# A change to a kernel

A Trainium2 kernel in raw Bass. Each change is traced through the code before it is run; then its result is given, and at the end why.

## The inputs

From the reference program:

~~~python
D_MODEL = 1024
BATCH = 1
SEQ = 1024
DEPTH = 1
DEC_BATCH = 1
DEC_SEQ = 32
PAST_LEN = 512
CHUNK = 64
D_PLE = 256
D_MIX = D_MODEL
D_A = D_MIX // 4
H_A = 4
GMLP_CHUNK = 128
D_B = D_MIX // 4
CONV_W = 3
D_C = D_MIX // 2
H_C = 4
DV_C = D_C // H_C
DK_C = DV_C // 2
GATE_RANK = 16
GATE_TAU = 16.0
D_FF = 2816
EPS = 1e-6
SPLIT_SIZES = (D_A, D_A, D_B, D_B, D_B, H_C * DK_C, H_C * DK_C, D_C, D_C, GATE_RANK)
P_TOT = sum(SPLIT_SIZES)
SPLIT_IDX = tuple(int(s) for s in np.cumsum(SPLIT_SIZES)[:-1])
kernel_name = "hybrid_streaming_gmlp_conv_gla_step"
_drawn_inputs = setup_inputs
def setup_inputs(seed: int = 0) -> dict:
    key = jax.random.key(seed)
    ks = jax.random.split(key, 32)
    def nrm(k, shape, scale=1.0):
        return jax.random.normal(k, shape, jnp.float32) * scale
    def gain(k, shape):
        return 1.0 + 0.05 * jax.random.normal(k, shape, jnp.float32)
    return {
        "x_prompt": nrm(ks[0], (BATCH, SEQ, D_MODEL)),
        "x_sample": nrm(ks[1], (DEC_BATCH, DEC_SEQ, D_MODEL)),
        "p_prompt": nrm(ks[2], (DEPTH, BATCH, SEQ, D_PLE)),
        "p_sample": nrm(ks[3], (DEPTH, DEC_BATCH, DEC_SEQ, D_PLE)),
        "state_conv": nrm(ks[4], (DEPTH, DEC_BATCH, CONV_W - 1, D_B)),
        "state_gla": nrm(ks[5], (DEPTH, DEC_BATCH, H_C, DK_C, DV_C), 0.5),
        "norm_ffn1": gain(ks[6], (DEPTH, D_MODEL)),
        "w_ffn1_gate": nrm(ks[7], (DEPTH, D_MODEL, D_FF), D_MODEL ** -0.5),
        "w_ffn1_up": nrm(ks[8], (DEPTH, D_MODEL, D_FF), D_MODEL ** -0.5),
        "w_ffn1_down": nrm(ks[9], (DEPTH, D_FF, D_MODEL), D_FF ** -0.5),
        "norm_mix": gain(ks[10], (DEPTH, D_MODEL)),
        "w_in": nrm(ks[11], (DEPTH, D_MODEL, P_TOT), D_MODEL ** -0.5),
        "w_s": nrm(ks[12], (DEPTH, H_A, GMLP_CHUNK, GMLP_CHUNK), GMLP_CHUNK ** -0.5),
        "b_s": 1.0 + 0.01 * jax.random.normal(ks[13], (DEPTH, H_A, GMLP_CHUNK), jnp.float32),
        "conv_w": nrm(ks[14], (DEPTH, CONV_W, D_B), CONV_W ** -0.5),
        "w_gate2": nrm(ks[15], (DEPTH, GATE_RANK, H_C * DK_C), GATE_RANK ** -0.5),
        "b_gate2": nrm(ks[16], (DEPTH, H_C * DK_C), 0.1),
        "gla_norm": gain(ks[17], (DEPTH, D_C)),
        "w_o": nrm(ks[18], (DEPTH, D_MIX, D_MODEL), D_MIX ** -0.5),
        "norm_ffn2": gain(ks[19], (DEPTH, D_MODEL)),
        "w_ffn2_gate": nrm(ks[20], (DEPTH, D_MODEL, D_FF), D_MODEL ** -0.5),
        "w_ffn2_up": nrm(ks[21], (DEPTH, D_MODEL, D_FF), D_MODEL ** -0.5),
        "w_ffn2_down": nrm(ks[22], (DEPTH, D_FF, D_MODEL), D_FF ** -0.5),
        "norm_ple": gain(ks[23], (DEPTH, D_MODEL)),
        "w_ple_gate": nrm(ks[24], (DEPTH, D_MODEL, D_MODEL), D_MODEL ** -0.5),
        "w_ple_proj": nrm(ks[25], (DEPTH, D_PLE, D_MODEL), D_PLE ** -0.5),
        "final_norm": gain(ks[26], (D_MODEL,)),
    }
def setup_inputs(seed=0):
    import zlib
    import numpy as np
    out = dict(_drawn_inputs(seed))
    spreads = {}
    factors = {'b_s': 8.0, 'gla_norm': 3.966, 'norm_ffn2': 3.879, 'norm_ple': 8.0}
    for name, (base, spread) in spreads.items():
        noise = np.random.default_rng([zlib.crc32(name.encode()), seed]).standard_normal(out[name].shape)
        drawn = base * np.exp(spread * noise) if base else spread * noise
        out[name] = __import__('jax').numpy.asarray(drawn.astype(out[name].dtype))
    for name, factor in factors.items():
        out[name] = (out[name] * factor).astype(out[name].dtype)
    return out
~~~

## The kernel

This version passes the check below. Parts that the changes do not touch are left out, as marked.

~~~python
from contextlib import ExitStack
import concourse.bass as bass
from concourse import mybir
P = 128
F32 = mybir.dt.float32
F32R = mybir.dt.float32r
ALU = mybir.AluOpType
ACT = mybir.ActivationFunctionType
def hybrid_trunk(nc, a, o):
    (y_prompt, y_sample, conv_prompt, gla_prompt, conv_sample, gla_sample, v_sample) = o
    depth, batch, seq, d_ple = a["p_prompt"].shape
    _, dec_batch, dec, d = a["x_sample"].shape[0:1] + a["x_sample"].shape[0:1] + a["x_sample"].shape[1:]
    assert depth == 1 and batch == 1 and dec_batch == 1
    ff = a["w_ffn1_gate"].shape[2]
    T = seq + dec
    KT = d // P
    FT = ff // P
    NB = 3
    TB = T // NB
    assert TB * NB == T and TB <= 512 and FT % 2 == 0
    NTILE = seq // P
    heads, dk, dv = a["state_gla"].shape[2:]
# ... lines 23 to 29 left out
    assert dec <= L and 2 * dk == P and dv == P and d_a == 2 * P
# ... lines 31 to 37 left out
    assert FT % 2 == 0 and KT % 2 == 0 and TQ * 4 == T and 2 * TQ == HT
# ... lines 39 to 46 left out
    assert UNITS % 2 == 0 and UP_UNITS % 2 == 0 and CHUNKS[-1][1] - CHUNKS[-1][0] < KP
    SET_A, SET_B = 0, 1
# ... lines 49 to 101 left out
    order = [(idx, m) for m in range(KP - 1) for idx in (0, 1, 2)]
    order += [(0, KP - 1)] + [(3, m) for m in range(KP)] + [(1, KP - 1), (2, KP - 1)]
    order += [(4, m) for m in range(KP)] + [(5, m) for m in range(KP)]
    for n, key in enumerate(order):
        X_OP_AT[1][key] = 5 * KP + 2 + n + 1
    for m in range(KP):
        X_OP_AT[1][6, m] = 11 * KP + 3
    def t3_at(f, m, late=False):
        if f == 0:
            return m + 1
        if m < KP - 1:
            return KP + (KP - 1) * late + m + 1
        return KP + 2 * (KP - 1) + late + 1
    ctx = ExitStack()
    with ctx:
        base = (nc.sbuf_base + 63) // 64 * 64
        top = [base]
        def at(name, shape, dt=F32, offset=None):
            n = 4
            for s in shape[1:]:
                n *= s
            if offset is None:
                offset = top[0]
                top[0] += (n + 31) // 32 * 32
            return nc.alloc_sbuf_tensor_at(name, shape, dt, offset=offset)
        ident = at("ident", [P, P])
        ones = at("ones", [P, P])
        rows = at("rows", [P, P])
        cols = at("cols", [P, 48])
        eps = at("eps", [P, 1])
# ... lines 132 to 137 stand in the diff
        late = x
        SLOT = 2 * KP * HT * 4
        OPS = top[0]
# ... lines 141 to 147 stand in the diff
        SLOT_OF = ((0, 1, 2, 3, 4, 5, 6), (4, 5, 6, 0, 2, 1, 3))
        HOLE = SLOT // 2 - HT * 4
        wpair = [at(f"wpair{b}", [P, KT, 2 * P], F32, STAGE + b * 2 * KT * P * 4) for b in range(2)]
        WOP = 2 * KP * P * 4
        wr_hi = [at(f"wr_hi{n}", [P, KP, P], F32R, RING + n * WOP) for n in range(NPROD)]
        wr_lo = [at(f"wr_lo{n}", [P, KP, P], F32R, RING + n * WOP + WOP // 2) for n in range(NPROD)]
        wr_raw = [at(f"wr_raw{n}", [P, KP, P], F32, RING + n * WOP + WOP // 2) for n in range(NPROD)]
        sr = at("sr", [P, 4, HT], F32, SPARE + P)
        hq = at("hq", [P, NPROD, HT], F32, x_at + KT // 2 * T * 4)
# ... lines 157 to 163 stand in the diff
        xin_s = at("xin_s", [P, d], F32, SPARE)
        x_scratch = at("x_scratch", [P, d], F32, SPARE + d * 4)
        assert NTILE * d * 4 <= 2 * SLOT and KP * T * 4 == SLOT
        xh = at("xh", [P, KT, T], F32R, OPS)
        xl = at("xl", [P, KT, T], F32R, OPS + 2 * SLOT)
        mix = at("mix", [P, 12, T], F32, OPS + 4 * SLOT)
        K_, KE, V_, VA, Q_ = 0, 2, 4, 8, 10
        top[0] = RING
        st_a = at("st_a", [P, 10, P])
        st_q = at("st_q", [P, heads, P])
        ke_n = at("ke_n", [P, 2, 2 * P])
        v_n = at("v_n", [P, D_C])
        a_t = at("a_t", [P, heads, P])
        va_n = at("va_n", [P, d_a])
        ws_t = at("ws_t", [P, heads, P])
        bias = at("bias", [P, NPAIR, P])
        s0 = at("s0", [P, NPAIR, P])
        s1 = at("s1", [P, NPAIR, P])
        s_in = at("s_in", [P, NPAIR, P])
        decay = at("decay", [P, NPAIR, 2 * NTILE + 1])
        w2 = at("w2", [P, 2 * P])
        ln = at("ln", [P, 16])
# ... lines 186 to 188 left out
        assert top[0] <= SPARE
# ... lines 190 to 195 left out
        assert RING + 6 * WOP + T * 4 <= SPARE + P
# ... lines 197 to 206 left out
        assert h32.manual_sbuf_range[1] <= OPS + 2 * SLOT + HOLE and top[0] <= OPS + 4 * SLOT
# ... lines 208 to 212 left out
        assert (NTILE + 1) * d_ple * 4 <= 3 * WOP and 2 * d * 4 <= 2 * WOP
        gl = mix[0:GL_ROWS, V_, :]
        gl_parts = at("gl_parts", [P, T], F32R, offset=st_a.manual_sbuf_range[0])[0:GL_ROWS]
        w2_parts = at("w2_parts", [P, 2 * P], F32R, offset=v_n.manual_sbuf_range[0])[0:GL_ROWS]
# ... lines 217 to 221 left out
        r_gate = at("r_gate", [P, T], offset=ke_n.manual_sbuf_range[0])
        assert ke_n.manual_sbuf_range[0] + T * 4 <= a_t.manual_sbuf_range[1] and 3 * ZW <= 4 * T
        ps = ctx.enter_context(nc.psum_tensor("ps", [P, 8, 512], F32))
        SETS = (0, 3)
# ... lines 226 to 259 left out
        ones_set = sem("ones_set")
# ... lines 261 to 277 left out
        inv_set = sem("inv_set")
# ... lines 279 to 333 left out
        oinv_set = sem("oinv_set")
# ... lines 335 to 410 left out
        r_sample = ps[:, SETS[SET_A], TB:TB + dec]
        r_sample_ffn = ps[:, 4, TB:TB + dec]
        def or_sample(h):
            return ps[:, SETS[g_r[1][0]], TB + h * dec:TB + (h + 1) * dec]
# ... lines 415 to 441 left out
        def rank_columns(b):
            return wst[b][:, :, 0:rank].unsqueeze(2).broadcast_to([P, KT, 3, rank])
# ... lines 444 to 463 left out
        assert n_rows <= 48
# ... lines 465 to 478 left out
        def _(sp):
# ... lines 480 to 572 left out
            for i, c in enumerate(tiles):
                load(u_va[0] + i, column_tile(a["w_in"], slice(c * P, c * P + P)))
                if i == 1:
# ... lines 576 to 582 left out
                    for h in range(heads):
                        sp.dma_start(bias[64 * (h % 2):64 * (h % 2) + 64, h // 2, :],
                                     a["b_s"][0, h:h + 1, :].broadcast_to([64, P])).then_inc(mix_in, 16)
# ... lines 586 to 622 left out
            for j in range(KT):
# ... lines 624 to 632 left out
                if j == 3:
                    sp.wait_ge(p_lo, NROUND)
                    sp.dma_start(g_final[:], a["final_norm"].rearrange("(o n) -> o n", o=1)
                                 .broadcast_to([P, d])).then_inc(gf_in, 16)
# ... lines 637 to 646 left out
        def _(pool):
# ... lines 648 to 653 left out
            def w_sums(u, i=0):
# ... lines 655 to 663 left out
                                   ).then_inc(s_sum, 1)
                pool.wait_ge(s_sum, nth(4, u, 1, i))
                pool.tensor_tensor(wr_raw[2][:, m], wr_raw[3][:, m], w_block(u, 1, 1, npair), ALU.subtract
                                   ).then_inc(s_sum, 1)
                if not first:
                    pool.wait_ge(prod, made(u - 1, 4, i))
                if u == UNITS:
                    pool.wait_ge(w_lo, u_wo[-1] + 1)
                pool.tensor_tensor(wr_raw[4][:, m], w_block(u, 1, 1, npair), w_block(u, 2, 1, npair),
                                   ALU.subtract).then_inc(s_sum, 1)
                if not first:
                    pool.wait_ge(prod, made(u - 1, 5, i))
                pool.wait_ge(s_sum, nth(4, u, 2, i))
                pool.tensor_tensor(wr_raw[5][:, m], w_block(u, 1, 2, npair), wr_raw[2][:, m], ALU.subtract
                                   ).then_inc(s_sum, 1)
            def ffn(f):
                u = UNITS * f
                if f == 0:
                    w_sums(u)
                w_sums(u + 1)
                with pool.Fori(0, PAIRS - 1) as i:
                    w_sums(u + 2, i)
                    w_sums(u + 3, i)
            pool.memset(ones[:], 1.0).then_inc(ones_set, 1)
# ... lines 688 to 693 stand in the diff
            pool.wait_ge(rs_cols, 1)
            pool.memset(reset[:], 1.0).then_inc(reset_set, 1)
            pool.wait_ge(reset_set, 1)
            pool.memset(reset[:].rearrange("p (b n) -> p b n", n=dec)[:, 0:T // dec:L // dec, 0:1], 0.0
                        ).then_inc(reset_set, 1)
            for m, big in ((keep_hi, 3e38), (keep_lo, -3e38)):
                pool.memset(m[:], big).then_inc(mask_set, 1)
            pool.wait_ge(mask_set, 2)
            for m in (keep_hi, keep_lo):
                pool.memset(m[0:L, L:P], 0.0).then_inc(mask_set, 1)
            pool.wait_ge(mask_set, 4)
            for m in (keep_hi, keep_lo):
                pool.affine_select(out=m[:], in_=m[:], compare_op=ALU.is_ge, fill=0.0, base=0,
                                   pattern=[[1, P]], channel_multiplier=-1).then_inc(mask_set, 1)
            pool.wait_ge(ws_landed, 16)
            pool.memset(ws_in[0:L, :, L:P], 0.0).then_inc(ws_masked, 1)
            pool.memset(ke_n[:], 0.0).then_inc(zeroed, 1)
            pool.memset(s0[:], 0.0).then_inc(zeroed, 1)
            for c in range(NPAIR):
                pool.wait_ge(e_pos, c + 1)
                pool.tensor_copy(decay[:, c, 0:2 * NTILE], mix[:, Q_ + c, L - 1:seq:L])
                pool.tensor_copy(decay[:, c, 2 * NTILE:2 * NTILE + 1], mix[:, Q_ + c, T - 1:T]
                                 ).then_inc(decay_set, 1)
# ... lines 717 to 774 left out
        def _(act):
            def split_hi(n, width=P):
# ... lines 777 to 783 left out
                if width == rank:
                    act.activation(rank_parts(b, 0), rank_columns(b), ACT.Copy).then_inc(w_hi, 1)
                else:
                    act.activation(wh[b][:], staged(n)[:], ACT.Copy).then_inc(w_hi, 1)
# ... lines 788 to 794 left out
            def x_copy(t):
                act.wait_ge(xt_full, t + 1)
                act.activation(x[:, :, rows_of(t)], x_ps(t)[:, :, 0:rows_of(t).stop - t * P], ACT.Copy
                               ).then_inc(xt_act, 1)
            def x_hi(norm, j):
                act.activation(xh_of(norm, j), x[:, j, :], ACT.Copy, scale=gain(norm, j)).then_inc(xg_hi, 1)
# ... lines 801 to 818 left out
            def norm_copies(norm):
                act.wait_ge(r_full, norm + 1)
                act.activation(r[:, 0:seq].rearrange("p (b n) -> p b n", b=2), ps[:, 6:8, :], ACT.Copy)
                act.activation(r[:, seq:T], r_sample if norm % 2 else r_sample_ffn, ACT.Copy
                               ).then_inc(r_set, 1)
            def w_op_hi(u, idx, i=0):
# ... lines 825 to 834 left out
                act.activation(wr_hi[idx][:, 0:npair], src, ACT.Copy).then_inc(wop_hi, 1)
            def x_part_hi(f, idx, m):
                k, t = {0: (1, 1), 1: (2, 1), 5: (2, 2)}[idx]
                act.activation(x_op_hi(f, idx)[:, m, :], x_block(k, t, m), ACT.Copy,
                               scale=gain(2 * f, 2 * m + k - 1)).then_inc(xop_hi, 1)
            def y12(f, m, idx):
                act.activation(x_op_raw(f, idx)[:, m, :], x_block(1, 2, m), ACT.Copy,
                               scale=gain(2 * f, 2 * m)).then_inc(y12_set, 1)
            def t1_hi(f, m, n):
                act.wait_ge(t1_raw, n)
                act.activation(x_op_hi(f, 3)[:, m, :], x_op_raw(f, 3)[:, m, :], ACT.Copy,
                               scale=gain(2 * f, 2 * m)).then_inc(xop_hi, 1)
            def t2_hi(f, m):
                act.wait_ge(t2_raw, KP * f + m + 1)
                act.activation(x_op_hi(f, 2)[:, m, :], x_op_raw(f, 2)[:, m, :], ACT.Copy
                               ).then_inc(xop_hi, 1)
            def t3_late_hi(m):
                act.wait_ge(t3_raw, t3_at(1, m, True))
                act.activation(x_op_hi(1, 4)[:, m, :], x_op_raw(1, 4)[:, m, :], ACT.Copy).then_inc(xop_hi, 1)
            def p_hi_round(g):
                w = min(4 * P, T - 4 * P * g)
                act.wait_ge(p_full, g + 1)
                act.activation(hp_hi[:, :, 4 * P * g:4 * P * g + w], p_ps(g)[:, :, 0:w], ACT.Copy).then_inc(p_hi, 1)
            def t4_hi(f):
                act.wait_ge(t4_raw, (KP + 1) * (f + 1))
                act.activation(x_op_hi(f, 6)[:], x_op_raw(f, 6)[:], ACT.Copy).then_inc(xop_hi, 1)
            def first_sum(u, idx, dst, i=0):
                act.wait_ge(prod, made(u, idx, i))
                act.activation(two(dst), product_of(u, idx), ACT.Copy).then_inc(act_rd, 1)
            def silu(q):
                act.activation(sr[:, q, :], sr[:, q, :], ACT.Silu).then_inc(silu_set, 1)
            def h_part_hi(u, n):
# ... lines 867 to 870 left out
                act.activation(x_op_hi(f, n)[:, 0:p1 - p0], x_op_raw(f, n)[:, KP - (p1 - p0):KP], ACT.Copy
# ... lines 872 to 961 left out
            def ffn_rest(f):
                up(f, 0)
                with act.Fori(0, PAIRS - 2) as i:
                    gate(f, 1, i)
                    up(f, 1, i)
                gate(f, PAIRS - 1)
                up(f, PAIRS - 1, last=True)
                for w in range(DOWN_UNITS):
                    down(f, w)
            def first_gate_end(f):
                u = UNITS * f
                norm_copies(2 * f)
                w_op_hi(u + 1, 0)
                w_op_hi(u + 1, 1)
                w_op_hi(u + 1, 3)
                w_op_hi(u + 1, 2)
                w_op_hi(u + 1, 4)
                act.wait_ge(g_set, 3 * PAIRS * f + 1)
                silu(0)
                w_op_hi(u + 1, 5)
                act.wait_ge(g_set, 3 * PAIRS * f + 2)
                silu(2)
# ... lines 984 to 989 stand in the diff
            x_square(2)
            x_copy(3)
            w_op_hi(0, 0)
            w_op_hi(0, 1)
            x_square(3)
            act.wait_ge(cols_set, 1)
            wait_copied(act, HALF_TILES)
            for m in range(KP):
                x_part_hi(0, 0, m)
            for m in range(KP):
                x_part_hi(0, 1, m)
            x_square(4)
            w_op_hi(0, 3)
            w_op_hi(0, 2)
            x_copy(5)
            x_square(5)
            w_op_hi(0, 4)
            x_copy(6)
            x_square(6)
            x_copy(7)
            x_square(7)
            x_square(8)
# ... lines 1012 to 1024 left out
            act.activation(x_op_hi(0, 4)[:], x_op_raw(0, 4)[:], ACT.Copy).then_inc(xop_hi, 1)
# ... lines 1026 to 1037 left out
            act.activation(w2_parts, w2[0:GL_ROWS, :], ACT.Copy).then_inc(w2_set, 1)
            act.wait_ge(free[g_gl[0]], released[g_gl[0]][g_gl[1]])
            act.activation(gl_parts, gl, ACT.Copy).then_inc(gl_set, 1)
# ... lines 1041 to 1064 left out
            def mixers(p, e, w=P):
# ... lines 1066 to 1073 left out
                for m in range(2):
                    last = act.activation(st_q[64 * m:64 * m + 64, m:heads:2, 0:w],
                                          mix[64 * m:64 * m + 64, Q_:Q_ + 2, bass.ds(t * P, w)], ACT.Copy)
# ... lines 1077 to 1080 left out
                act.activation(wh[n % 2][:], wst[n % 2][:], ACT.Copy).then_inc(w_hi, 1)
# ... lines 1082 to 1084 left out
                act.activation(v_n[0:w, :], ps[0:w, 3, :], ACT.Copy).then_inc(v_n_set, 1)
# ... lines 1086 to 1088 left out
                act.activation(mix[:, V_:V_ + heads, bass.ds(t * P, w)],
                               ps[:, 6, :].rearrange("p (h i) -> p h i", h=heads)[:, :, 0:w], ACT.Copy
# ... lines 1091 to 1104 left out
            def conv_first(c):
# ... lines 1106 to 1109 left out
                act.activation(cacc, zp[:, c, 0:ZW - 2], ACT.Copy, scale=cols[:, tap:tap + 1]
# ... lines 1111 to 1115 left out
            def y_part(k):
# ... lines 1117 to 1128 left out
                act.activation(xh[:, k, :], y_of(k), ACT.Copy).then_inc(y_hi, 1)
# ... lines 1130 to 1199 left out
            for j in range(KT):
                if j == 0:
# ... lines 1202 to 1204 left out
                    act.activation(wph[:, :, 0:P], wpst[:, :, 0:P], ACT.Copy).then_inc(wp_hi, 1)
# ... lines 1206 to 1209 left out
                if j == 0:
                    act.activation(wph[:, :, P:d], wpst[:, :, P:d], ACT.Copy).then_inc(wp_hi, 1)
# ... lines 1212 to 1247 left out
        @block.vector
        def _(dve):
            def split_lo(n, width=P):
                b = n % 2
                dve.wait_ge(w_hi, n + 1)
                if width == rank:
                    dve.tensor_tensor(rank_parts(b, 1), rank_columns(b), rank_parts(b, 0).bitcast(F32),
                                      ALU.subtract).then_inc(w_lo, 1)
                else:
                    dve.tensor_tensor(wl[b][:], staged(n)[:], wh[b][:].bitcast(F32), ALU.subtract
                                      ).then_inc(w_lo, 1)
            def x_lo(norm, j):
                dve.wait_ge(xg_hi, xg_before(norm) + j + 1)
                dve.scalar_tensor_tensor(xl_of(norm, j), x[:, j, :], gain(norm, j),
                                         xh_of(norm, j).bitcast(F32), ALU.mult, ALU.subtract
                                         ).then_inc(xg_lo, 1)
            def x_copy(t):
                dve.wait_ge(xt_full, t + 1)
                dve.tensor_copy(x[:, :, rows_of(t)], x_ps(t)[:, :, 0:rows_of(t).stop - t * P]
                                ).then_inc(xt_dve, 1)
            def finish_norm(norm):
                dve.wait_ge(rms_set, norm + 1)
# ... lines 1270 to 1275 stand in the diff
                    dve.wait_ge(sq_added, (KT - 1) * (norm - 1) + j - 1)
                dve.tensor_tensor(sum_of[norm][:], sum_of[norm][:], sq_of(norm, j)[:], ALU.add
                                  ).then_inc(sq_added, 1)
            def w_op_lo(u, idx, i=0):
                npair = pairs_of(u)
                m = slice(0, npair)
                dve.wait_ge(wop_hi, nth(NPROD, u, HI_AT[idx], i))
                if idx in (0, 1, 6):
                    n, k = {0: (1, 1), 1: (1, 2), 6: (2, 2)}[idx]
                    src = w_block(u, n, k, npair)
                else:
                    if idx in (2, 3):
                        dve.wait_ge(s_sum, nth(4, u, 4 if idx == 2 else 2, i))
                    src = wr_raw[idx][:, m]
                dve.tensor_tensor(wr_lo[idx][:, m], src, wr_hi[idx][:, m].bitcast(F32), ALU.subtract
                                  ).then_inc(wop_lo, 1)
            def w_sum(u, n):
                npair = pairs_of(u)
                m = slice(0, npair)
                wait_w_pair(dve, u)
                if n == 1:
                    dve.wait_ge(prod, made(u - 1, 3))
                    dve.tensor_tensor(wr_raw[3][:, m], w_block(u, 2, 1, npair), w_block(u, 2, 2, npair), ALU.add
                                      ).then_inc(s_sum, 1)
                elif n == 2:
                    dve.wait_ge(s_sum, nth(4, u, 1))
                    dve.tensor_tensor(wr_raw[2][:, m], wr_raw[3][:, m], w_block(u, 1, 1, npair), ALU.subtract
                                      ).then_inc(s_sum, 1)
                elif n == 3:
                    dve.wait_ge(prod, made(u - 1, 4))
                    dve.tensor_tensor(wr_raw[4][:, m], w_block(u, 1, 1, npair), w_block(u, 2, 1, npair),
                                      ALU.subtract).then_inc(s_sum, 1)
                else:
                    dve.wait_ge(prod, made(u - 1, 5))
                    dve.wait_ge(s_sum, nth(4, u, 2))
                    dve.tensor_tensor(wr_raw[5][:, m], w_block(u, 1, 2, npair), wr_raw[2][:, m], ALU.subtract
                                      ).then_inc(s_sum, 1)
            def x_part_lo(f, idx, m):
                k, t = {0: (1, 1), 1: (2, 1), 5: (2, 2)}[idx]
                dve.wait_ge(xop_hi, X_OP_AT[f][idx, m])
                dve.scalar_tensor_tensor(x_op_lo(f, idx)[:, m, :], x_block(k, t, m),
                                         gain(2 * f, 2 * m + k - 1), x_op_hi(f, idx)[:, m, :].bitcast(F32),
                                         ALU.mult, ALU.subtract).then_inc(xop_lo, 1)
            def t1_sum(f, m0, m1):
                dve.tensor_tensor(x_op_raw(f, 3)[:, m0:m1, :], x_block(1, 2)[:, m0:m1], x_block(1, 1)[:, m0:m1],
                                  ALU.subtract).then_inc(t1_raw, 1)
            def t3_sum(f, m):
                dve.wait_ge(y12_set, t3_at(f, m))
                dve.scalar_tensor_tensor(x_op_raw(f, 4 if f == 0 else 2)[:, m, :], x_block(2, 2, m),
                                         gain(2 * f, 2 * m + 1), x_op_raw(f, 2)[:, m, :],
                                         ALU.mult, ALU.subtract).then_inc(t3_raw, 1)
            def t3_late_sum(m):
                dve.wait_ge(y12_set, t3_at(1, m, True))
                dve.scalar_tensor_tensor(x_op_raw(1, 4)[:, m, :], x_block(2, 2, m), gain(2, 2 * m + 1),
                                         x_op_raw(1, 4)[:, m, :], ALU.mult, ALU.subtract).then_inc(t3_raw, 1)
# ... lines 1331 to 1335 left out
            def t2_lo(f, m):
                dve.wait_ge(xop_hi, X_OP_AT[f][2, m])
                dve.tensor_tensor(x_op_lo(f, 2)[:, m, :], x_op_raw(f, 2)[:, m, :],
                                  x_op_hi(f, 2)[:, m, :].bitcast(F32), ALU.subtract).then_inc(xop_lo, 1)
            def t1_lo(f, m):
                dve.wait_ge(xop_hi, X_OP_AT[f][3, m])
                dve.scalar_tensor_tensor(x_op_lo(f, 3)[:, m, :], x_op_raw(f, 3)[:, m, :], gain(2 * f, 2 * m),
                                         x_op_hi(f, 3)[:, m, :].bitcast(F32), ALU.mult, ALU.subtract
                                         ).then_inc(xop_lo, 1)
            def t3_late_lo(m):
                dve.wait_ge(xop_hi, X_OP_AT[1][4, m])
                dve.tensor_tensor(x_op_lo(1, 4)[:, m, :], x_op_raw(1, 4)[:, m, :],
                                  x_op_hi(1, 4)[:, m, :].bitcast(F32), ALU.subtract).then_inc(xop_lo, 1)
            def t4_sums(f):
                for m in range(KP):
                    dve.scalar_tensor_tensor(x_op_raw(f, 6)[:, m, :], x_block(2, 1, m), gain(2 * f, 2 * m + 1),
                                             x_op_hi(f, 2)[:, m, :].bitcast(F32), ALU.mult, ALU.subtract
# ... lines 1353 to 1355 left out
                dve.tensor_tensor(x_op_raw(f, 6)[:], x_op_raw(f, 6)[:], x_op_lo(f, 2)[:].bitcast(F32),
                                  ALU.subtract).then_inc(t4_raw, 1)
            def t4_lo(f):
                dve.wait_ge(xop_hi, X_OP_AT[f][6, 0])
                dve.tensor_tensor(x_op_lo(f, 6)[:], x_op_raw(f, 6)[:], x_op_hi(f, 6)[:].bitcast(F32),
                                  ALU.subtract).then_inc(xop_lo, 1)
# ... lines 1362 to 1381 left out
            def h_part_lo(u, n):
# ... lines 1383 to 1387 left out
                dve.tensor_tensor(x_op_lo(f, n)[:, low], x_op_raw(f, n)[:, low],
                                  x_op_hi(f, n)[:, 0:p1 - p0].bitcast(F32), ALU.subtract).then_inc(hop_lo, 1)
# ... lines 1390 to 1427 left out
            def h_sums(k, i=0):
                dve.wait_ge(h_set, 3 * k + 3 + 3 * i)
                dve.tensor_tensor(hq[:, 4, :], hq[:, 5, :], hq[:, 3, :], ALU.subtract).then_inc(t_set, 1)
                dve.wait_ge(t_set, 4 * k + 1 + 4 * i)
                dve.tensor_tensor(hq[:, 2, :], hq[:, 4, :], hq[:, 0, :], ALU.add).then_inc(t_set, 1)
                dve.tensor_tensor(hq[:, 3, :], hq[:, 3, :], hq[:, 0, :], ALU.subtract).then_inc(t_set, 1)
# ... lines 1434 to 1438 left out
            def h_last_sum(u, k, i=0):
                dve.wait_ge(dve_rd, drained(u, 4, i))
                dve.wait_ge(t_set, 4 * k + 2 + 4 * i)
                dve.tensor_tensor(hq[:, 6, :], hq[:, 1, :], hq[:, 2, :], ALU.subtract).then_inc(t_set, 1)
# ... lines 1443 to 1630 left out
            dve.tensor_tensor(x_op_lo(0, 4)[:], x_op_raw(0, 4)[:], x_op_hi(0, 4)[:].bitcast(F32), ALU.subtract
# ... lines 1632 to 1658 left out
            dve.tensor_tensor(w2_parts[rows_], w2[rows_, :], w2_parts[rows_].bitcast(F32), ALU.subtract
# ... lines 1660 to 1662 left out
            dve.tensor_tensor(gl_parts[rows_], gl[rows_], gl_parts[rows_].bitcast(F32), ALU.subtract
# ... lines 1664 to 1679 left out
            for c in range(NPAIR):
# ... lines 1681 to 1683 left out
                dve.tensor_tensor(mix[:, K_ + c, :], mix[:, K_ + c, :], mix[:, KE + c, :], ALU.subtract
# ... lines 1685 to 1696 left out
            for c in range(NPAIR):
# ... lines 1698 to 1703 left out
                dve.tensor_tensor(mix[:, KE + c, 0:seq].rearrange("p (b n) -> p b n", n=L),
                                  mix[:, K_ + c, 0:seq].rearrange("p (b n) -> p b n", n=L),
                                  decay[:, c, 0:2 * NTILE].unsqueeze(2).broadcast_to([P, 2 * NTILE, L]),
# ... lines 1707 to 1716 left out
            def mixers(p, e, w=P):
# ... lines 1718 to 1723 left out
                dve.tensor_tensor(wl[n % 2][:], wst[n % 2][:], wh[n % 2][:].bitcast(F32), ALU.subtract
# ... lines 1725 to 1745 left out
                dve.tensor_scalar(va_n[0:w, :], va, ln[0:w, 6:7], ln[0:w, 9:10], ALU.subtract, ALU.mult
# ... lines 1747 to 1750 left out
                dve.tensor_tensor(a_t[0:w, :, 0:w],
                                  ps[:, 5, :].rearrange("p (h i) -> p h i", h=heads)[0:w, :, 0:w],
                                  keep_hi[0:w, 0:w].unsqueeze(1).broadcast_to([w, heads, w]), ALU.min
                                  ).then_inc(a_bounded, 1)
                dve.wait_ge(a_bounded, t + 1)
                dve.tensor_tensor(a_t[0:w, :, 0:w], a_t[0:w, :, 0:w],
                                  keep_lo[0:w, 0:w].unsqueeze(1).broadcast_to([w, heads, w]), ALU.max
# ... lines 1758 to 1776 left out
                        last = dve.scalar_tensor_tensor(s0[:, c, :], s1[:, c, :],
                                                        decay[:, c, bass.ds(2 * t + 1, 1)],
                                                        ps[:, 7, 2 * P + c * P:3 * P + c * P],
                                                        ALU.mult, ALU.add)
                    last.then_inc(s0_set, 1)
                    dve.wait_ge(full[SET_A], g_big[0][1] + 1 + t)
                    dve.tensor_tensor(blocks(late[:, bass.ds(t, 1), :].rearrange("p a n -> p (a n)")),
                                      banks(SET_A), blocks(r[:]), ALU.mult).then_inc(free[SET_A], 1)
            dve.wait_ge(spilled, 16 * (KT + 1))
            dve.wait_ge(mix_in, 16 * N_MIX_IN)
            dve.wait_ge(mask_set, 6)
            over_token_tiles(dve, mixers)
            def scale_r(h):
                src = result(g_r[h])
                if h > 0:
                    dve.wait_ge(yc_set, h)
                else:
                    dve.wait_ge(o_full, NTILE + 1)
                dve.tensor_tensor(blocks(r_gate[:]), src, blocks(r[:]), ALU.mult
                                  ).then_inc(free[g_r[h][0]], 1)
            def o_invert():
                dve.wait_ge(orms_set, 1)
                by_head = [t[:].rearrange("p (h t) -> p h t", h=heads) for t in (ricol, rcol)]
# ... lines 1800 to 1805 stand in the diff
                dve.wait_ge(or_samples, 1)
                for h in range(heads):
                    o_ = mix[:, V_ + h, seq:T]
                    dve.scalar_tensor_tensor(o_, or_sample(h), o_gain(h), o_, ALU.mult, ALU.mult)
            def o_norm(h):
                dve.wait_ge(or_full, h + 1)
                o_ = mix[:, V_ + h, 0:seq].rearrange("p (b n) -> p b n", b=2)
                dve.scalar_tensor_tensor(o_, ps[:, 6:8, :], o_gain(h), o_, ALU.mult, ALU.mult
                                         ).then_inc(o_normed, 1)
            def conv(c):
                dve.wait_ge(conv_begun, c + 1)
                for m in range(1, 3):
                    if m > 1:
                        dve.wait_ge(conv_acc, 2 * c + m - 1)
                    tap = row_of["conv_w"] + 2 * m + c
                    dve.scalar_tensor_tensor(cacc, zp[:, c, m:m + ZW - 2], cols[:, tap:tap + 1], cacc,
                                             ALU.mult, ALU.add).then_inc(conv_acc, 1)
            def y_part(k):
                dve.wait_ge(y_hi, k + 1)
                dve.tensor_tensor(xl[:, k, :], y_of(k), xh[:, k, :].bitcast(F32), ALU.subtract
                                  ).then_inc(y_lo, 1)
            scale_r(0)
# ... lines 1828 to 1904 left out
            def p_lo_round(g):
# ... lines 1906 to 1908 left out
                dve.tensor_tensor(hp_lo[:, :, cs], p_ps(g)[:, :, 0:w], hp_hi[:, :, cs].bitcast(F32), ALU.subtract
                                  ).then_inc(p_lo, 1)
            def wp_part_lo(n, cs):
                dve.wait_ge(wp_hi, n + 1)
                dve.tensor_tensor(wpl[:, :, cs], wpst[:, :, cs], wph[:, :, cs].bitcast(F32), ALU.subtract
# ... lines 1914 to 1956 left out
            def y_inverse(t):
                rs = fin_row(t)
                dve.wait_ge(fin_root, t + 1)
                dve.reciprocal(ricol[rs, t:t + 1], rcol[rs, t:t + 1]).then_inc(fin_inv, 1)
            def y_rows(t):
# ... lines 1962 to 1965 left out
                dve.scalar_tensor_tensor(y_out(t)[rs].rearrange("p (b n) -> p b n", b=2), fin_ps(t)[rs],
                                         ricol[rs, t:t + 1], g_final[rs].rearrange("p (b n) -> p b n", b=2),
# ... lines 1968 to 1981 left out
        def _(pe):
# ... lines 1983 to 1990 left out
                        last = pe.matmul(out(blk), w_, x_[:, blk * TB:blk * TB + TB],
                                         start=start and w_ is w_hi_ and x_ is x_hi_,
                                         stop=stop and w_ is w_lo_)
                return last
            def project(n, s, ready=None, hooks={}, norm=1, tell_used=False):
                pe.wait_ge(w_lo, n + 1)
                b = n % 2
                for k in range(KT):
                    if ready is not None:
                        pe.wait_ge(ready[0], ready[1] + k + 1)
                    last = three_passes(lambda blk: ps[:, SETS[s] + blk, 0:TB], wh[b][:, k, :], wl[b][:, k, :],
                                        xh_of(norm, k), xl_of(norm, k), range(NB), k == 0, k == KT - 1)
                    if k == KT - 1:
                        last.then_inc(full[s], 1)
                    elif tell_used:
                        last.then_inc(xh_used, 1)
                    if k in hooks:
                        hooks[k]()
            def sums(column_sums, rows_sem, rows_val, signal, c0=0, bank=6):
                pe.wait_ge(rows_sem, rows_val)
                for t in range(NTILE + 1):
                    w = P if t < NTILE else dec
# ... lines 2013 to 2031 stand in the diff
                npair = pairs_of(u)
                out = bank_of(u, idx)
                xh_, xl_ = x_op_hi(f, idx), x_op_lo(f, idx)
                pe.wait_ge(wop_lo, nth(NPROD, u, LO_AT[idx], i))
                for m in range(npair):
                    if ready:
                        pe.wait_ge(xop_lo, X_OP_AT[f][idx, m])
                    for w_, x_, n in ((wr_hi, xh_, m), (wr_hi, xl_, KP - npair + m), (wr_lo, xh_, m)):
                        for h in range(2):
                            last = pe.matmul(ps[:, out + h, 0:TQ], w_[idx][:, m, :],
                                             x_[:, n, h * TQ:h * TQ + TQ],
                                             start=idx in (0, 1, 3) and m == 0 and w_ is wr_hi and x_ is xh_,
                                             stop=m == npair - 1 and w_ is wr_lo,
                                             skip_group_check=idx not in (0, 1, 3))
                    if m == npair - 1:
                        last.then_inc(prod, 1)
                    if m in beside:
                        beside[m]()
            def up_unit(u, i=0):
                v = up_before(u)
                f = u // UNITS
                local = u % UNITS
# ... lines 2054 to 2103 left out
                    up_unit(u + 3, i)
                up_unit(u + UP_UNITS - 2)
                up_unit(u + UP_UNITS - 1)
                for w in range(DOWN_UNITS):
                    down_unit(f, w)
            def x_tile(t):
                pe.wait_ge(x_in[t], 16)
                if t == 6:
                    pe.wait_ge(cols_set, 2)
                earlier = [u for u in range(t) if X_BANKS[u] == X_BANKS[t]]
                if earlier:
                    wait_copied(pe, earlier[-1] + 1)
                w = P if t < NTILE else dec
                src = xin[:, t, :] if t < NTILE else xin_s[0:dec, :]
                for j in range(KT):
                    last = pe.transpose(x_ps(t)[:, j, 0:w], src[:, j * P:j * P + P], ident[0:w, 0:w])
                last.then_inc(xt_full, 1)
            def rows_as_columns(n):
                if n == n_rows:
                    pe.wait_ge(small_in, 16 * (len(ROWS) - 1))
                    pe.wait_ge(cols_set, 1)
                pe.transpose(ps[:, 7, 0:n], rows[0:n, :], ident[0:n, 0:n]).then_inc(rows_t, 1)
# ... lines 2126 to 2132 stand in the diff
            for t in range(1, HALF_TILES):
                x_tile(t)
            wait_copied(pe, HALF_TILES)
            ffn(0)
            def project_rank(n, s):
                pe.wait_ge(w_lo, n + 1)
                for k in range(KT):
                    pe.wait_ge(xg_lo, xg_before(1) + k + 1)
                    for x_ in (xh, xl):
                        for blk in range(NB):
                            last = pe.matmul(ps[0:GL_ROWS, SETS[s] + blk, 0:TB], wh[n % 2][:, k, 0:GL_ROWS],
                                             x_[:, k, blk * TB:blk * TB + TB],
                                             start=k == 0 and x_ is xh, stop=k == KT - 1 and x_ is xl)
                    if k == KT - 1:
                        last.then_inc(full[s], 1)
            wait_free(*g_gl)
            project_rank(u_gl, SET_A)
            wait_free(*g_va[0])
            project(u_va[0], SET_B, hooks={1: lambda: norm_sums(1), 4: lambda: norm_spread(1)})
            wait_free(*g_va[1])
            def gate_z(c):
                s, use = g_z[c]
# ... lines 2155 to 2164 left out
            for h in range(heads):
                last = pe.transpose(ps[:, 6, h * P:h * P + P], ws_in[:, h, :], ident[:])
# ... lines 2167 to 2171 left out
            def mixers(p, e, w=P):
# ... lines 2173 to 2200 left out
                for c in range(2):
                    pe.transpose(ps[0:w, 4, c * P:c * P + P], stat[:, KE + c, :], ident[:])
                for c in range(2):
                    pe.transpose(ps[0:w, 4, 2 * P + c * P:3 * P + c * P], stat[:, VA + c, :], ident[:])
                for h in range(heads):
                    if first and h == heads - 1:
                        pe.wait_ge(free[SET_A], released[SET_A][g_qkv[7][1]])
                    last = pe.transpose(ps[0:w, 3, h * P:h * P + P], stat[:, V_ + h, :], ident[:])
# ... lines 2209 to 2215 left out
                def beside(ks):
                    for k in ks:
                        last = three_passes(lambda blk: ps[:, blk, 0:TB], wh[b][:, k, :], wl[b][:, k, :],
# ... lines 2219 to 2238 left out
                                     start=True, stop=True)
                last.then_inc(gm_full, 1)
                beside((3, 4, 5))
                pe.wait_ge(a_masked, t + 1)
                pe.wait_ge(s1_set, t + (0 if sample else 1))
                if not first:
                    pe.wait_ge(o_set, t)
                for h in range(heads):
                    pe.matmul(ps[:, 6, h * P:h * P + w], v_n[0:w, h * P:h * P + P], a_t[0:w, h, 0:w],
                              start=h == 0, stop=False)
                for c in range(NPAIR):
                    for m in range(nblk):
                        state = s_in if sample else (s0, s1)[m]
                        bw = w // nblk
                        last = pe.matmul(of_pair(6, c, m * bw, bw), state[:, c, :],
                                         st_q[:, 2 * c:2 * c + 2, m * bw:m * bw + bw],
                                         start=False, stop=c == NPAIR - 1 and m == nblk - 1)
                last.then_inc(o_full, 1)
                beside((6, 7))
            over_token_tiles(pe, mixers)
            def o_sums(h):
                if h == 0:
# ... lines 2261 to 2274 stand in the diff
                       {0: lambda: (o_spread_samples(), o_spread(0)), 3: lambda: o_spread(1),
                        6: lambda: o_spread(2)},
                       {2: lambda: o_spread(3)}]
            for done_with_bank in (gm_set, va_n_set, a_bounded):
                pe.wait_ge(done_with_bank, NTILE + 1)
            for h in range(1, heads):
                wait_free(*g_r[h])
                project(u_r[h], g_r[h][0], hooks=r_hooks[h - 1], tell_used=h == heads - 1)
            for j in range(KT):
                wait_free(*g_wo[j])
                project(u_wo[j], g_wo[j][0], (y_lo, 0) if j == 0 else None, tell_used=j == KT - 1)
            ffn(1)
            def p_round(g):
                if g == 0:
                    pe.wait_ge(p_in, 48)
                elif g == 1:
                    pe.wait_ge(dve_rd, drained(2 * UNITS - 1, 7))
                else:
                    pe.wait_ge(p_lo, 1)
                for t in range(4 * g, min(4 * g + 4, NTILE + 1)):
                    w = P if t < NTILE else dec
                    for c in range(2):
                        last = pe.transpose(p_ps(g)[:, c, t % 4 * P:t % 4 * P + w],
                                            pnat[0:w, t, c * P:c * P + P], ident[0:w, 0:w])
# ... lines 2299 to 2320 left out
            def out_tile(t):
# ... lines 2322 to 2325 left out
                for j in range(KT):
                    last = pe.transpose(fin_ps(t)[:, j // 4, j % 4 * P:j % 4 * P + P], x[:, j, t0:t0 + P],
                                        ident[:])
# ... lines 2329 to 2332 left out
            for blk in range(NB):
                for k in range(KT):
# ... lines 2335 to 2337 left out
                    last = three_passes(lambda blk: ps[:, 2 * blk, 0:TB], wh[n % 2][:, k, :], wl[n % 2][:, k, :],
# ... lines 2339 to 2370 left out
    heads, dk, dv = inputs["state_gla"].shape[2:]
# ... lines 2372 to 2379 left out
~~~

## The check

Each version is built for the chip and then run in the instruction-level simulator with its race detector on. The run must end, and the outputs must be finite and agree with the reference within bounds. A version can fail by a data race, a semaphore race, a deadlock, NaN or inf, wrong values, a read of memory that it has not written, or a refusal by the build. The simulator fills memory that was never written with NaN and refuses most reads of bytes that still belong to an earlier tile.

## Change 1, to the kernel above

~~~diff
--- before.py
+++ after.py
@@ -132,6 +132,9 @@
         ss = at("ss", [P, NTILE + 1])
         rcol = at("rcol", [P, heads * (NTILE + 1)])
         ricol = at("ricol", [P, heads * (NTILE + 1)])
+        ri_hi = at("ri_hi", [P, heads * (NTILE + 1)], F32R)
+        ri_lo = at("ri_lo", [P, heads * (NTILE + 1)], F32R)
+        ident_r = at("ident_r", [P, P], F32R, offset=ident.manual_sbuf_range[0])
         r = at("r", [P, T])
         x_at = top[0]
         x = at("x", [P, KT, T])
@@ -141,7 +144,7 @@
         STAGE = OPS + NPROD * SLOT
         RING = STAGE + 4 * KT * P * 4
         SPARE = RING + NPROD * 2 * KP * P * 4
-        assert SPARE + 2 * KT * P * 4 + 1152 <= nc.sbuf_usable_end, (SPARE, nc.sbuf_usable_end)
+        assert SPARE + 2 * KT * P * 4 + 384 <= nc.sbuf_usable_end, (SPARE, nc.sbuf_usable_end)
         op_hi = [at(f"op_hi{s}", [P, KP, HT], F32R, OPS + s * SLOT) for s in range(NPROD)]
         op_lo = [at(f"op_lo{s}", [P, KP, HT], F32R, OPS + s * SLOT + SLOT // 2) for s in range(NPROD)]
         op_raw = [at(f"op_raw{s}", [P, KP, HT], F32, OPS + s * SLOT + SLOT // 2) for s in range(NPROD)]
@@ -157,7 +160,7 @@
         assert NPROD * HT <= KT // 2 * T
         wst = [at(f"wst{b}", [P, KT, P], F32, STAGE + b * KT * P * 4) for b in range(2)]
         wh = [at(f"wh{b}", [P, KT, P], F32R, STAGE + (2 + b) * KT * P * 4) for b in range(2)]
-        wl = [at(f"wl{b}", [P, KT, P], F32R, SPARE + 1152 + b * KT * P * 4) for b in range(2)]
+        wl = [at(f"wl{b}", [P, KT, P], F32R, SPARE + 384 + b * KT * P * 4) for b in range(2)]
         wst_o = [at(f"wst_o{b}", [P, KT, P], F32, RING + (4 + b) * WOP) for b in range(2)]
         assert KT * P * 4 == WOP
         xin = at("xin", [P, NTILE, d], F32, OPS + 5 * SLOT)
@@ -688,6 +691,7 @@
             pool.memset(eps[:], EPS).then_inc(ones_set, 1)
             pool.memset(ident[:], 0.0).then_inc(ones_set, 1)
             pool.wait_ge(ones_set, 3)
+            pool.memset(ricol[:], 1.0).then_inc(ones_set, 1)
             pool.affine_select(out=ident[:], in_=ident[:], compare_op=ALU.not_equal, fill=1.0, base=0,
                                pattern=[[-1, P]], channel_multiplier=1).then_inc(ones_set, 1)
             ffn(0)
@@ -984,6 +988,8 @@
                 w_op_hi(u + 1, 6)
                 act.wait_ge(g_set, 3 * PAIRS * f + 3)
                 silu(1)
+            act.wait_ge(ones_set, 5)
+            act.activation(ident_r[:], ident[:], ACT.Copy).then_inc(ones_set, 1)
             x_square(0)
             x_copy(1)
             x_square(1)
@@ -1270,6 +1276,11 @@
                 dve.reciprocal(ricol[:, 0:NTILE], rcol[:, 0:NTILE])
                 dve.reciprocal(ricol[0:dec, NTILE:NTILE + 1], rcol[0:dec, NTILE:NTILE + 1]
                                ).then_inc(inv_set, 1)
+                dve.wait_ge(inv_set, 3 * norm + 1)
+                dve.tensor_copy(ri_hi[:, 0:NTILE + 1], ricol[:, 0:NTILE + 1]).then_inc(inv_set, 1)
+                dve.wait_ge(inv_set, 3 * norm + 2)
+                dve.tensor_tensor(ri_lo[:, 0:NTILE + 1], ricol[:, 0:NTILE + 1],
+                                  ri_hi[:, 0:NTILE + 1].bitcast(F32), ALU.subtract).then_inc(inv_set, 1)
             def add_square(norm, j):
                 dve.wait_ge(sq_set, KT * (norm - 1) + j + 1)
                 if j > 1:
@@ -1800,6 +1811,10 @@
                 dve.reciprocal(by_head[0][:, :, 0:NTILE], by_head[1][:, :, 0:NTILE])
                 dve.reciprocal(by_head[0][0:dec, :, NTILE], by_head[1][0:dec, :, NTILE]
                                ).then_inc(oinv_set, 1)
+                dve.wait_ge(oinv_set, 1)
+                dve.tensor_copy(ri_hi[:], ricol[:]).then_inc(oinv_set, 1)
+                dve.wait_ge(oinv_set, 2)
+                dve.tensor_tensor(ri_lo[:], ricol[:], ri_hi[:].bitcast(F32), ALU.subtract).then_inc(oinv_set, 1)
             def o_gain(h):
                 return cols[:, row_of["gla_norm"] + h:row_of["gla_norm"] + h + 1]
             def o_norm_samples():
@@ -2013,19 +2028,20 @@
                     last = pe.matmul(ps[0:w, bank, c0 + t:c0 + t + 1], column_sums[:, t * P:t * P + w],
                                      ones[:, 0:1], start=True, stop=True)
                 last.then_inc(signal, 1)
-            def across(out, inv, c):
+            def across(out, c):
                 w = out.shape[1]
-                return pe.matmul(out, inv[0:w, c:c + 1].broadcast_to([w, P]), ident[0:w, 0:w],
-                                 start=True, stop=True)
+                pe.matmul(out, ri_hi[0:w, c:c + 1].broadcast_to([w, P]), ident_r[0:w, 0:w], start=True, stop=False)
+                return pe.matmul(out, ri_lo[0:w, c:c + 1].broadcast_to([w, P]), ident_r[0:w, 0:w],
+                                 start=False, stop=True)
             def spread(c0, signal):
                 for t in range(NTILE):
-                    last = across(ps[:, 6 + t // 4, t % 4 * P:t % 4 * P + P], ricol, c0 + t)
+                    last = across(ps[:, 6 + t // 4, t % 4 * P:t % 4 * P + P], c0 + t)
                 last.then_inc(signal, 1)
             def norm_sums(norm):
                 sums(sum_of[norm], sq_added, (KT - 1) * norm, rs_cols, bank=sums_bank(norm))
             def norm_spread(norm):
-                pe.wait_ge(inv_set, norm + 1)
-                across(r_sample if norm % 2 else r_sample_ffn, ricol, NTILE)
+                pe.wait_ge(inv_set, 3 * norm + 3)
+                across(r_sample if norm % 2 else r_sample_ffn, NTILE)
                 spread(0, r_full)
             def product(u, idx, i=0, ready=False, beside={}):
                 f = u // UNITS
@@ -2126,7 +2142,7 @@
             pe.wait_ge(ones_set, 1)
             for _ in range(7):
                 pe.matmul(ps[:, 7, 0:P], ones[:], ones[:], start=True, stop=True)
-            pe.wait_ge(ones_set, 4)
+            pe.wait_ge(ones_set, 6)
             x_tile(0)
             pe.wait_ge(gain_in, 16)
             rows_as_columns(KT)
@@ -2261,14 +2277,14 @@
                     pe.wait_ge(o_set, NTILE + 1)
                 sums(osq, osq_set, h + 1, os_cols, h * (NTILE + 1))
             def o_spread(h):
-                pe.wait_ge(oinv_set, 1)
+                pe.wait_ge(oinv_set, 3)
                 if h > 0:
                     pe.wait_ge(o_normed, h)
                 spread(h * (NTILE + 1), or_full)
             def o_spread_samples():
-                pe.wait_ge(oinv_set, 1)
+                pe.wait_ge(oinv_set, 3)
                 for h in range(heads):
-                    last = across(or_sample(h), ricol, h * (NTILE + 1) + NTILE)
+                    last = across(or_sample(h), h * (NTILE + 1) + NTILE)
                 last.then_inc(or_samples, 1)
             r_hooks = [{1: lambda: o_sums(0), 2: lambda: o_sums(1), 4: lambda: o_sums(2),
                         5: lambda: o_sums(3)},
~~~

### Trace

1. The diff, hunk by hunk.
- New SBUF tensors: `ri_hi`, `ri_lo` ([128, 36] F32R) and `ident_r`, an F32R alias at the offset of `ident`.
- The space assert uses 384 instead of 1152; `wl[b]` moves to `SPARE + 384 + b*4096`.
- Pool: a new `memset(ricol, 1.0)`, with one more increment of `ones_set`.
- Act: `wait_ge(ones_set, 5)`, then an in-place copy `ident` to `ident_r`, increment of `ones_set`.
- DVE `finish_norm`: writes `ri_hi`, `ri_lo` columns 0:9; three increments of `inv_set` per norm.
- DVE `o_invert`: writes all 36 columns; three increments of `oinv_set`.
- PE `across`: two F32R matmuls, `start=True` then `start=False`; `norm_spread` waits `3*norm+3`.
- PE start-up wait on `ones_set` goes from 4 to 6.
- PE `o_spread`, `o_spread_samples` wait on `oinv_set` 3.

2. Layout. With heads = 4 and NTILE = 8, each new tensor takes 36*4 = 144 bytes, rounded to 160. `top` grows by 320, so `x_at`, `OPS`, `STAGE`, `RING` and `SPARE` all shift up by 320. The end of `wl` moves by +320 − 768 = −448 bytes, so the assert is easier to meet than before.

3. Does the moved `wl` overlap new neighbours? `wl[0]` covered SPARE+1152..5248 and now covers SPARE+384..4480. `sr` sits at `SPARE + P` with 4*528*4 = 8448 bytes, SPARE+128..8576; `xin_s` and `x_scratch` cover SPARE..8192. All of these overlapped `wl` before, so their lifetimes were already separated from it; the new range adds no printed tensor. `assert RING + 6 * WOP + T * 4 <= SPARE + P` describes a row of 4224 bytes: with SPARE = RING + 7*4096 it ends at SPARE+128, below 384. `assert top[0] <= SPARE` bounds the mixer tensors. Lines 186 to 212 are partly left out; anything they place in SPARE+384..1152 cannot be checked.

4. `ones_set` by hand. Pool: `ones` 1, `eps` 2, `ident` 3, `wait_ge(ones_set, 3)`, then `ricol` memset and `affine_select` bring it to 5. Act waits for 5, which needs all five Pool increments in whatever order the last two land, and adds the sixth. PE waits for 6, which needs all six. Both changed waits name a full total and are unambiguous. The value 4 can now be met by the `ricol` memset without `affine_select`. The only printed wait on 4 is the PE's, which the diff changes to 6. `pe.wait_ge(ones_set, 1)` is untouched and precedes nothing new. Other waiters, such as a reader of `eps`, would stand in left-out lines.

5. Deadlock at start-up? Act's new wait depends on Pool alone, and Pool reaches `affine_select` after waiting only on its own memsets. PE's `x_tile(0)` waits for Act's copy, which stands before `x_square(0)` and `x_copy(1)`, so Act does not need `xt_full` to reach it. Lines just above 984 are function bodies, as the printed `first_gate_end` shows. No cycle forms.

6. The alias. Act reads `ident` and writes `ident_r` on the same 512 bytes per partition, element for element at the same address; 0.0 and 1.0 survive rounding. Afterwards `x_tile` runs `pe.transpose(..., ident[0:w, 0:w])` and `rows_as_columns` uses `ident[0:n, 0:n]`: these read under the name `ident` bytes last written under `ident_r`. Ordering is closed by `pe.wait_ge(ones_set, 6)`, which precedes every transpose in the PE's stream. Is the read refused as another tensor's data? The rule as stated concerns bytes that still belong to an earlier tile. Here both names have written all the bytes before the first read: `ident` by `memset` and `affine_select`, `ident_r` by the copy. Whether the later write under the F32R name takes the bytes away from `ident` is simulator behaviour on which the Trainium skill does not say anything. A related case is in-place `op_raw`/`op_lo` at one offset, but there the printed reads follow the last writer's name, so this step stays open as a risk.

7. `inv_set` by hand. Norm 0: the second reciprocal gives 1, wait `3*0+1`, copy gives 2, wait 2, subtract gives 3, PE waits 3. Norm 1: 4, 5, 6; PE waits 6. Norm 2: 7, 8, 9; norm 3: 10, 11, 12. Each increment is separated from the next by a wait. The first reciprocal carries no increment; the Trainium skill, "PSUM — Partial Sum Buffer", states that VectorE's queue is strict FIFO, and the increment on the second covers the pair, while the new copy waits on that semaphore instead of trusting the pipeline.

8. Unwritten bytes. The reciprocal writes column 8 on partitions 0:32 only, but `tensor_copy(ri_hi[:, 0:NTILE + 1], ricol[:, 0:NTILE + 1])` reads all 128. `pool.memset(ricol[:], 1.0)` supplies partitions 32:128, and also columns 17, 26, 35 for `o_invert`. The memset is ordered before DVE's writes through Act's `wait_ge(ones_set, 5)` and `rms_set`. `ri_hi` and `ri_lo` columns 0:9 are written before `norm_spread`; all 36 before `o_spread` and `o_spread_samples`, whose last column is 3*9+8 = 35.

9. Write after read on `ri_hi`, `ri_lo`. Norm n's copy overwrites what `norm_spread(n-1)` read. It follows `dve.wait_ge(rms_set, norm + 1)`, downstream of `norm_sums(norm)`, which the PE runs after the earlier spread; matmuls complete in program order, as the Trainium skill, "TensorE: Matmul & The Clock Gate", states. `o_invert` follows `orms_set`, downstream of `o_sums`, after `norm_spread(1)`. `finish_norm(2)` lies after the `u_wo` projections, hence after `o_spread(3)`. On DVE, the next reciprocal into `ricol` comes after that same chain, which passed through increment `3*norm+3`. `oinv_set` runs 1, 2, 3 and the PE waits for 3.

10. PSUM. Each `across` opens with `start=True`, clearing the bank's bits, writes its columns, and the second matmul adds on exactly those columns straight after. For t = 0..3 bank 6, t = 4..7 bank 7; finished blocks keep their data when a later start clears bits. The sample outputs at columns 352.. of banks 0, 4 or `SETS[g_r[1][0]]` already used `start=True` at the same point in the stream, so no further open group is disturbed. `then_inc` rides on the returned second matmul.

11. Operands and values. Both matmul inputs are F32R and were written as F32R outputs by Act and DVE, which is the hi/lo scheme of `three_passes`. New is an F32R stationary operand with step 0, `broadcast_to([w, P])`; `rank_columns` broadcasts only an Act source. Widths are 128 and 32, even, on 128 output partitions from 0. On a zero-step float32r weight the Trainium skill does not say. Numerically hi + lo through an exact identity restores the reciprocal to near fp32.

12. Weighing. No printed line yields a certain fault: all semaphore totals agree and every new read has a writer. The open risks, in the order met: a build refusal of the broadcast F32R weight or of the alias, then a refusal of the `ident` read in `x_tile(0)` after the write under `ident_r`, then an unseen tenant of SPARE+384..1152. The riskiest new access is that transpose's read of `ident`, ordered by `pe.wait_ge(ones_set, 6)`. The forecast is a pass.

Verdict before the run: it passes the check (chance of passing: 62 in 100).

### Result

The version read memory that it had not written, or went out of bounds.

~~~text
RuntimeError: Attempt to read data for sbuf tensor ident_49 (id: 6) accessed memory that's potentially conflicting with
  - ident_r_59 (line 126, 
~~~

## Trying a fix

Step 6 found this fault and left it open: `ident_49` (id 6) is the tensor read, and `ident_r_59` the alias that wrote its bytes last; the message is cut after "line 126,". A repair must give every later reader, left-out ones included, the alias's name.

~~~diff
--- before.py
+++ after.py
@@ -125,5 +125,5 @@
                 top[0] += (n + 31) // 32 * 32
             return nc.alloc_sbuf_tensor_at(name, shape, dt, offset=offset)
-        ident = at("ident", [P, P])
+        ident_f = at("ident", [P, P])
         ones = at("ones", [P, P])
         rows = at("rows", [P, P])
@@ -135,5 +135,6 @@
         ri_hi = at("ri_hi", [P, heads * (NTILE + 1)], F32R)
         ri_lo = at("ri_lo", [P, heads * (NTILE + 1)], F32R)
-        ident_r = at("ident_r", [P, P], F32R, offset=ident.manual_sbuf_range[0])
+        ident_r = at("ident_r", [P, P], F32R, offset=ident_f.manual_sbuf_range[0])
+        ident = ident_r[:].bitcast(F32)
         r = at("r", [P, T])
         x_at = top[0]
@@ -690,8 +691,8 @@
             pool.memset(ones[:], 1.0).then_inc(ones_set, 1)
             pool.memset(eps[:], EPS).then_inc(ones_set, 1)
-            pool.memset(ident[:], 0.0).then_inc(ones_set, 1)
+            pool.memset(ident_f[:], 0.0).then_inc(ones_set, 1)
             pool.wait_ge(ones_set, 3)
             pool.memset(ricol[:], 1.0).then_inc(ones_set, 1)
-            pool.affine_select(out=ident[:], in_=ident[:], compare_op=ALU.not_equal, fill=1.0, base=0,
+            pool.affine_select(out=ident_f[:], in_=ident_f[:], compare_op=ALU.not_equal, fill=1.0, base=0,
                                pattern=[[-1, P]], channel_multiplier=1).then_inc(ones_set, 1)
             ffn(0)
@@ -990,5 +991,5 @@
                 silu(1)
             act.wait_ge(ones_set, 5)
-            act.activation(ident_r[:], ident[:], ACT.Copy).then_inc(ones_set, 1)
+            act.activation(ident_r[:], ident_f[:], ACT.Copy).then_inc(ones_set, 1)
             x_square(0)
             x_copy(1)
~~~

`ident_f` is read for the last time by Act's copy, and all transposes then read `ident`, an fp32 view of `ident_r`, after `ones_set` 6. Space and counts stay the same. New is slicing a bitcast view, and a left-out line could use `ident` as a tensor handle. The moved `wl` and the values that the zero-step F32R weight gives have not been tested by the first run, which stopped early. A pass is likelier than not. Chance of passing: 73 in 100.

The patched version passed the check.

The run confirms that with these names the whole change passes the check; no hunk was tested alone, and the patched version was not run on a chip. The patch quiets the check: addresses, waits and instructions stay as they were, and nothing is given up. "A repair must give every later reader" is too strong: 512 bytes of its own for `ident_r` would also end the overlap, if 64 bytes beyond the original end fit. The message, as printed, speaks of a conflict, not of a last writer, when it names `ident_r_59`.

## Why change 1 failed

The deciding rule comes from the message and the run of the patch, read with the check's statement, not from a skill page: aliased bytes belong to the tensor that wrote them last, and most reads under the other name are refused, this one among them. In the earlier kernel no printed line aliased `ident`, so its transposes read the tensor that Pool had written.

By the code, only the checker objects: the semaphore orders the read after the copy, and the bytes hold 0.0 and 1.0 under either name. A chip run of either version: not run.

The trace in hindsight. Step 6 found the place and did not follow it through: it argued "both names have written all the bytes before the first read" and left the matter "open as a risk". It did not decide whether an earlier write under a name keeps that name's claim. The printed aliases point to the last writer as the owner: `wr_lo[idx]` is written over `wr_raw[idx]` and read by the PE as `wr_lo`, and F32 reads of F32R data use `.bitcast(F32)` on the writer's tensor.

Step 12 is false where it says "No printed line yields a certain fault". It named this read the riskiest new access, noted that `pe.wait_ge(ones_set, 6)` orders it, and forecast a pass. The wait settles order, not ownership; by putting the read after the copy it makes the refusal certain on every schedule. Its other risks, the broadcast F32R weight and the moved `wl`, stand in the patched version, which passed. Step 11 is also false, with no bearing on this failure, where it says that `rank_columns` broadcasts "only an Act source": DVE's `split_lo` reads it too. The counts in steps 2, 4 and 7 hold on recount.

To carry over. When a change adds a tensor at the offset of a live one and writes through it, list every later read under the old name of bytes that have not been written again under that name: the simulator refuses most such reads, however well they are ordered. A `.bitcast` view of the last-written tensor passed here.
